# A change to a kernel

A Trainium2 kernel in raw Bass. Each change is traced through the code before it is run; then its result is given, and at the end why.

## The inputs

From the reference program:

~~~python
D_MODEL = 1024
BATCH = 1
SEQ = 1024
DEPTH = 2
HEAD_DIM = 64
Q_HEADS = 8
KV_HEADS = 2
GROUP = Q_HEADS // KV_HEADS
ATTN_WIDTH = Q_HEADS * HEAD_DIM
KV_WIDTH = KV_HEADS * HEAD_DIM
WINDOW = 128
BLOCK = 128
POOL_WIDTH = D_MODEL - ATTN_WIDTH
POOL_WINDOWS = (2, 4, 8, 16)
POOL_GROUPS = len(POOL_WINDOWS)
POOL_GC = POOL_WIDTH // POOL_GROUPS
EVEN_IN = ATTN_WIDTH + 2 * KV_WIDTH + ATTN_WIDTH + POOL_WIDTH + POOL_WIDTH
EVEN_MIX = ATTN_WIDTH + POOL_WIDTH
CONV_WIDTH = D_MODEL
CONV_K = 31
ODD_IN = 3 * CONV_WIDTH
EPS = 1e-6
NEG = -1e30
N_EVEN = (DEPTH + 1) // 2
N_ODD = DEPTH // 2
DEPTH_2 = 1
N_META = 16
D_MIX = D_MODEL
D_ATTN = D_MIX // 2
N_ATTN_HEADS = D_ATTN // HEAD_DIM
D_CONV = D_MIX - D_ATTN
N_CONV_GROUPS = D_CONV // HEAD_DIM
CONV_WIDTH_2 = 3
D_FF = 4 * D_MODEL
Q_BLOCK = 128
EPS_2 = 1e-5
NEG_INF = -1e30
D_IN_PROJ = 3 * D_ATTN + N_ATTN_HEADS + 3 * D_CONV
_drawn_inputs = setup_inputs
def setup_inputs(seed=0):
    out = dict(first_inputs(seed))
    for name, value in second_inputs(seed + 1).items():
        if name != "x":
            out[name + "_2"] = value
    return out
def setup_inputs(seed=0):
    import zlib
    import numpy as np
    out = dict(_drawn_inputs(seed))
    spreads = {}
    factors = {'a_sinks': 3.003,
     'c_ln_b': 3.596,
     'norm_mix_g_2': 3.249,
     'out_norm_g_2': 40.784,
     'norm_mlp_g_2': 12.432,
     'final_norm_g_2': 19.163}
    for name, (base, spread) in spreads.items():
        noise = np.random.default_rng([zlib.crc32(name.encode()), seed]).standard_normal(out[name].shape)
        drawn = base * np.exp(spread * noise) if base else spread * noise
        out[name] = __import__('jax').numpy.asarray(drawn.astype(out[name].dtype))
    for name, factor in factors.items():
        out[name] = (out[name] * factor).astype(out[name].dtype)
    return out
~~~

## The kernel

This version passes the check below. Parts that the changes do not touch are left out, as marked.

~~~python
from contextlib import ExitStack
import concourse.bass as bass
from concourse import mybir
ALU = mybir.AluOpType
ACT = mybir.ActivationFunctionType
AX = mybir.AxisListType
F32 = mybir.dt.float32
F32R = mybir.dt.float32r
BF16 = mybir.dt.bfloat16
I32 = mybir.dt.int32
P = 128
S = 1024
# ... lines 13 to 19 left out
META = 16
# ... lines 21 to 36 left out
FG = 4
# ... lines 38 to 51 left out
P_IN1A = len(WORDER)
WORDER += [C_IN1 + 3 * g + n for g in GLU_ORDER for n in (1, 0)]
P_IN1B = len(WORDER)
WORDER += [C_IN1 + 3 * g + n for g in GLU_ORDER[:5] for n in (1, 0)]
P_GATEA = len(WORDER)
WORDER += [C_IN1 + 3 * g + 2 for g in range(KD)]
P_IN1C = len(WORDER)
LAST_GLU = [(g, n) for g in GLU_ORDER[5:] for n in (1, 0)]
LAST_GLU[3], LAST_GLU[4] = LAST_GLU[4], LAST_GLU[3]
WORDER += [C_IN1 + 3 * g + n for g, n in LAST_GLU]
P_OUT1A = len(WORDER)
WORDER += list(range(C_OUT1, C_IN2))
P_GATEB = len(WORDER)
WORDER += [C_IN1 + 3 * g + 2 for g in range(KD)]
P_IN2A = len(WORDER)
WORDER += list(range(C_IN2, C_IN2 + 8))
P_OUT1B = len(WORDER)
WORDER += list(range(C_OUT1, C_IN2))
P_KA = len(WORDER)
WORDER += list(range(C_IN2 + 17, C_IN2 + 21))
P_IN2B = len(WORDER)
WORDER += list(range(C_IN2, C_IN2 + 8)) + list(range(C_IN2 + 17, C_IN2 + 21))
P_REST = len(WORDER)
REST = [*range(C_IN2 + 8, C_IN2 + 17), *range(C_IN2 + 21, C_IN2 + 25)]
WORDER += REST
P_OUT2 = len(WORDER)
OUT2 = (0, 4, 1, 5, 2, 6, 3, 7)
WORDER += [C_OUT2 + k for k in OUT2]
P_MLP = len(WORDER)
FF1 = [C_MLP + (f if f < FG else 2 * FG * (f // FG) - FG + f % FG) for f in range(NG * FG)]
FF2 = [C_MLP + (2 * FG * (f // FG + 1) if f // FG < NG - 1 else 2 * FG * NG - FG) + f % FG for f in range(NG * FG)]
assert sorted(FF1 + FF2) == list(range(C_MLP, C_END))
NP = NG * FG // 2
WORDER += [FF1[0], FF1[2]]
P_END = len(WORDER)
EARLY = ((0, 1), (1, 1), (0, 2), (1, 2))
PRODUCTS = list(EARLY) + [(n, q) for n in range(2) for q in (5, 6, 7, 4, 3)]
# ... lines 89 to 99 stand in the diff
HIGHS = [o for k in range(4) for o in ((0, k), (1, k), (0, k + 4))] + [(i, part) for i in (3, 2, 4) for part in range(2)]
LOWS = list(HIGHS)
# ... lines 102 to 107 stand in the diff
TILES += [(c // FG + (c % FG > 0), r) for c in range(1, NC) for r in ((6,), (0, 1), (2, 3), (4, 5))[c % FG]
          if c // FG + (c % FG > 0) < NG]
COPIES = [(0, 2), (1, 2)] + [(n, 1) for n in range(NP)]
JOBS = [(OUT0, k, 0) for k in range(KD)] + [(OUT0, k, 1) for k in range(KD)]
JOBS += [(n, g, 0) for g in GLU_ORDER for n in (N_B, N_A)]
JOBS += [(n, g, 1) for g in GLU_ORDER[:5] for n in (N_B, N_A)]
JOBS += [(N_G, g, 0) for g in range(KD)]
JOBS += [((N_A, N_B)[n], g, 1) for g, n in LAST_GLU]
JOBS += [(OUT1, k, 0) for k in range(KD)]
JOBS += [(N_G, g, 1) for g in range(KD)]
JOBS += [(IN2, c, 0) for c in range(8)]
JOBS += [(OUT1, k, 1) for k in range(KD)]
JOBS += [(IN2, c, 0) for c in range(17, 21)]
JOBS += [(IN2, c, 1) for c in (*range(8), *range(17, 21))]
JOB = {job: n for n, job in enumerate(JOBS)}
ADDS = [P_IN1A + n for n in range(10, 16)] + [P_IN1B + n for n in range(10)] + [P_GATEA + n for n in range(8)]
ADDS += [P_IN1C, P_IN1C + 1, P_IN1B + 4, P_IN1B + 7, P_GATEA + 1, P_GATEA + 4]
ADDS += [P_IN1C + n for n in range(3, 6)] + [P_OUT1A + n for n in range(8)] + [P_GATEB + n for n in range(8)]
ADDS += [P_IN2A + n for n in range(6)] + [P_OUT1A + 2, P_OUT1A + 5, P_GATEB + 1, P_GATEB + 3, P_GATEB + 5]
ADDS.sort()
assert len(ADDS) == 2 * (TAPS - 1) and ADDS[TAPS - 2] == P_IN1C + 1
USE0 = KD
USE = {C_IN0 + n: USE0 + i for i, n in enumerate(ORDER0)}
USE.update({c: USE0 + 18 + n for n, c in enumerate(REST)})
USE.update({C_OUT2 + n: USE0 + 18 + len(REST) + n for n in range(KD)})
USE_MLP = USE0 + 18 + len(REST) + KD
X_IN0, X_OUT0, X_IN1, X_OUT1, X_IN2, X_MLP = 0, (8, 16), (24, 32), (40, 56), (48, 64), 72
G_PRE0, G_POST0, G_PRE1, G_POST1, G_DWB, G_LNG, G_LNB, G_MIX, G_OUTN, G_MLP = range(10)
NGAIN = 10
NW = 3
N_PRE0, N_MLP = range(2)
H_POST0, H_PRE1, H_LN, H_POST1, H_MIX = range(5)
LA = LB = 264
SQ_BANK = {(0, H_POST0): 6, (0, H_PRE1): 6, (0, H_LN): 6, (0, H_POST1): 5, (0, H_MIX): 5,
           (1, H_POST0): 5, (1, H_PRE1): 6, (1, H_LN): 7, (1, H_POST1): 7, (1, H_MIX): 7}
ADD_BANK = {(0, H_POST0): 7, (1, H_POST0): 7, (0, H_POST1): 6, (1, H_POST1): 4}
# ... lines 144 to 158 left out
def build(nc, x, meta, weights, gains, taps, pool_w, pool_scale, conv_w, b_f, sinks, final_g, out):
    with ExitStack() as ctx:
# ... lines 161 to 171 left out
        X = fixed("X", [P, KD, S])
# ... lines 173 to 184 left out
        IDENT = fixed("IDENT", [P, P])
# ... lines 186 to 206 left out
        XTOK = at("XTOK", [P, NB, D], area)
# ... lines 208 to 223 left out
        TAPW = at("TAPW", [P, KD, TAPS], area + 74688)
# ... lines 225 to 248 left out
        PT2 = [at(f"PT2_{n}", [P, HALF], o) for n, o in enumerate((o_xh + 47104, o_s[0] + 8704, o_s[0] + 10752))]
# ... lines 250 to 259 left out
        XSH = at("XSH", [P, 4, HALF], o_xh, F32R)
        XSL = at("XSL", [P, 4, HALF], o_xh + 8192, F32R)
        XKH = at("XKH", [P, 4, S], o_xh + 16384, F32R)
# ... lines 263 to 291 left out
        OPR = [at(f"OPR{n}", [P, 2, HALF], o) for n, o in enumerate(o_op)]
        OPL = [at(f"OPL{n}", [P, 2, HALF], o, F32R) for n, o in enumerate(o_op)]
        OPH = [at(f"OPH{n}", [P, 2, HALF], o + 4096, F32R) for n, o in enumerate(o_op)]
        o_v = (area + 32768, area + 40960)
        VS = [at(f"VS{e}", [P, 4, 2, P], o) for e, o in enumerate(o_v)]
        VSL = [at(f"VSL{e}", [P, 4, 2, P], o, F32R) for e, o in enumerate(o_v)]
        VSH = [at(f"VSH{e}", [P, 4, 2, P], o + 4096, F32R) for e, o in enumerate(o_v)]
        o_acc = ([o_x + 4096 * n for n in range(4)], [o_x + 14336 + 4096 * n for n in range(4)],
                 [o_x + 28672, area + 24576, area + 28672, o_xh + 63488], [o_xh + 49152 + 4096 * n for n in range(4)])
        ACC = [[at(f"ACC{j}_{n}", [P, (S, S, S, HALF)[n]], o) for n, o in enumerate(o_acc[j])] for j in range(FG)]
# ... lines 302 to 305 left out
        PS = ctx.enter_context(nc.psum_tensor("PS", [P, 8 * HALF], F32))
# ... lines 307 to 314 left out
        def bank(b, n=1):
# ... lines 316 to 327 left out
        evacuated = sem("evacuated")
# ... lines 329 to 335 left out
        n_wide = sem("n_wide")
# ... lines 337 to 428 left out
        ff_took = sem("ff_took")
        ff_copied = sem("ff_copied")
# ... lines 431 to 433 left out
        stored = [sem(f"stored{n}") for n in range(4)]
# ... lines 435 to 454 left out
        MAXES = {}
        for c in range(1, PAIRS):
            for t in range(2 * NB):
                MAXES[2 * PER_HEAD * (c - 1) + 8 + t + t // NB] = (2 * c + t // NB, t % NB)
        TURNS = {2 * PER_HEAD * (c - 1) + n: 2 * c + e for c in range(1, PAIRS) for e, n in ((0, 16), (1, 25))}
        W_DONE = [(psum_full, USE0 + c + 1) for c in range(P_OUT0[0])]
        n = 0
        for p in range(P_OUT0[0], P_REST):
            n += 1
            W_DONE.append((half_full, n))
        n = USE0 + 18
        for p in range(P_REST, P_MLP):
            n += 1
            W_DONE.append((psum_full, n))
        assert n == USE_MLP
        C1 = (P_MLP % NW, (P_MLP + 1) % NW)
        C2 = (P_MLP + 2) % NW
        V = (C1[0], C2, C1[1])
        def c1_count(n):
            return 16 * len(range(C1[n % 2], P_END, NW)) + 16 * (n // 2)
        def c2_slot(n):
            return C2 if n % 2 == 0 else NW
        def c2_count(n):
            return 16 * (n // 2 + 1) + (16 * len(range(C2, P_END, NW)) if n % 2 == 0 else 0)
        def v_count(i):
            u = V[i % 3]
            ff1 = NP // 2 if u == C2 else NP // 2 - 1
            return 16 * (len(range(u, P_END, NW)) + ff1 + i // 3 + 1)
        def w_low(*which):
            return P_END + W_LOWS.index(which) + 1
        def x_high(*which):
            return X_MLP + HIGHS.index(which) + 1
        def x_low(*which):
            return X_MLP + LOWS.index(which) + 1
        BANKS = ({1: 2, 2: 2, 5: 4, 3: 4, 6: 5, 7: 6, 4: 6}, {1: 3, 2: 3, 5: 1, 3: 1, 6: 7, 7: 0, 4: 0})
        def product_bank(n, q):
# ... lines 491 to 500 stand in the diff
            return ACC[j][n][:, half * HALF:(half + 1) * HALF]
        def op_slot(g, r):
            return (7 * g + r) % 12
        def op_in(r):
            return x_in[2 + r] if r < 6 else sa_in[0]
        def op_count(g, r):
            return (16 if r < 6 else 8 * NP) + 16 * (g + 1)
        def v_blocks(t, i):
            return t[:, V[i % 3], :].rearrange("p (e a b m) -> p e a b m", e=2, a=2, b=2)
        def rows_of(n, q):
            return R11B[:] if q == 0 and n % 2 else STAGE[:, q, :]
        def highs_done(i, a):
            return i + 1 if i < 7 else 7 + 2 * (i - 7) + a + 1
        def lows_done(i):
            return i + 1 if i < 7 else 7 + 2 * (i - 6)
        def tiles_at(c):
            gr = c // FG + (c % FG > 0)
            return [(gr, r) for r in ((6,), (0, 1), (2, 3), (4, 5))[c % FG] if gr < NG]
        T_OUT = len(SUMS)
        H_OUT = len(SUMS) + 4 * NP
        S_OUT = 4 * NP
        TAKES = len(TAKEN)
        def c2_raw(n):
            return WRAW[:, C2, :] if n % 2 == 0 else WRAW3[:]
        def c2_high(n):
            return WH[:, C2, HALF:] if n % 2 == 0 else WH3[:, HALF:]
        def c2_low(n):
            return WL[:, C2, HALF:] if n % 2 == 0 else WL3[:, HALF:]
        def rows(t, halves=slice(0, 4)):
            return t[:, halves, :].rearrange("p a b -> p (a b)")
        def tokens(h):
            return slice(h * HALF, (h + 1) * HALF)
        def conv_out(h):
            return slice(0, HALF) if h == 0 else slice(TAPS - 1 + HALF, TAPS - 1 + S)
        def taps_of(h):
            return [*range(1, TAPS), 0] if h == 0 else list(range(TAPS))
# ... lines 537 to 561 left out
        def _(sp):
# ... lines 563 to 672 left out
            sp.wait_ge(psum_full, USE_MLP)
# ... lines 674 to 678 left out
            sp.wait_ge(t_sum, SUMS.index((3, 3)) + 1)
# ... lines 680 to 691 left out
            def load_op(gr, r):
                if gr >= 1:
                    sp.wait_ge(a_hi, highs_done(TILES.index((gr - 1, r)), 0))
                sp.dma_start(OPR[op_slot(gr, r)][:], AD[gr, r]).then_inc(op_in(r), 16)
            def kept(gr):
                for q in (0, 2, 3):
                    sp.wait_ge(stored[q], 16 * (2 * gr + 2))
                sp.wait_ge(stored[1], 64 * (2 * gr + 2))
# ... lines 700 to 703 left out
            def load_h(m):
# ... lines 705 to 707 left out
                sp.wait_ge(ff_took, TOOK[NP - 1, R12])
# ... lines 709 to 737 left out
            for i in range(3, NC):
# ... lines 739 to 745 left out
                if i % FG == 2 and gr >= 2 and gr < NG:
                    kept(gr)
                    for r in range(5):
                        made_v(FG * (gr - 2) + 3, ORDER[r + 2])
# ... lines 750 to 754 left out
            for b in range(NB):
                sp.wait_ge(o_ready, b + 1)
                sp.dma_start(out[b * P:(b + 1) * P, :], OT[:, b % 4, :]).then_inc(stored[b % 4], 16)
            for n in range(4):
                sp.wait_ge(stored[n], (64 if n == 1 else 16) * NP + 16 * (NB // 4))
        @block.gpsimd
        def _(pool):
# ... lines 762 to 837 left out
            def add_tap(n):
# ... lines 839 to 843 left out
                g.tensor_tensor(dst, SSUMH[1], SQH[:, 1, i % 2, :], ALU.add).then_inc(tap_added, 1)
# ... lines 845 to 865 left out
            def sums(n):
# ... lines 867 to 869 left out
                if n == 1:
                    pool.wait_ge(x_kept, 16 * (4 + 2 * KD))
                    pool.wait_ge(t_sum, SUMS.index((3, 3)) + 1)
                g.tensor_tensor(t[:, 0, :], c2[:, 0:HALF], c2[:, HALF:], ALU.add).then_inc(ff_sum, 1)
# ... lines 874 to 888 left out
            for p in range(P_END):
# ... lines 890 to 892 left out
                for n, q in enumerate(ADDS):
                    if q == p:
                        add_tap(n)
                for b in BUILT.get(p, ()):
# ... lines 897 to 921 left out
            pool.wait_ge(psum_full, USE_MLP)
# ... lines 923 to 947 left out
            def sums_v(i):
# ... lines 949 to 956 left out
                g.tensor_tensor(t[:, 0], raw[:, 1, :, 0, :], raw[:, 1, :, 1, :], ALU.add).then_inc(ff_sum, 1)
# ... lines 958 to 985 left out
            for i in range(2, NC):
                if i + 1 < NC:
                    high_v(i + 1)
                sums_v(i)
            for j in range(FG - 1):
                pool.wait_ge(evacuated, accumulated(NC - FG + j, 2))
                g.tensor_tensor(acc(j, 2), acc(j, 2), acc(j, 1), ALU.add).then_inc(ff_sum, 1)
                pool.wait_ge(evacuated, accumulated(NC - FG + j, 3))
                pool.wait_ge(ff_took, TAKES + 5 * j + 4)
                g.tensor_tensor(acc(j, 3), acc(j, 3), acc(j, 6), ALU.add).then_inc(ff_sum, 1)
        @block.tensor
        def _(pe):
            full = Signal(psum_full)
            def transposes_in():
                pe.wait_ge(consts, 2)
                for b in range(NB):
# ... lines 1002 to 1004 left out
                    for k in range(KD):
                        last = nc.tensor.transpose(slot(b)[:, k * P:(k + 1) * P], XTOK[:, b, k * P:(k + 1) * P], IDENT[:])
                    full.by(last)
            def three(dst, wh, wl, xh, xl, first, last, cols=None):
                for n, (w, v) in enumerate(((wh, xh), (wh, xl), (wl, xh))):
                    for a, b in cols or ((0, HALF), (HALF, S)):
                        m = nc.tensor.matmul(dst[:, a:b], w, v[:, a:b], start=first and n == 0,
                                             stop=last and n == 2)
                return m
            def chunk(p, x_ready, meta=False, hooks=None):
# ... lines 1015 to 1019 left out
                for k in range(KD):
                    for hook in (hooks or {}).get(k, ()):
# ... lines 1022 to 1103 left out
            def block0():
# ... lines 1105 to 1112 left out
                def pool_mix(g):
                    if g == 0:
                        pe.wait_ge(evacuated, USE0 + 18)
                    elif g == 1:
                        pe.wait_ge(s0_max, UNITS0)
                    elif g == 2:
# ... lines 1119 to 1198 left out
            def mean1(h, first, end):
                for i in range(first, end):
# ... lines 1201 to 1203 left out
                    elif (c, h) in TAP_GROUPS:
                        pe.wait_ge(group_ready, TAP_GROUPS.index((c, h)) + 1)
                    else:
                        pe.wait_ge(cf_ready[h], CONV_GROUPS[h].index(c) + 1)
# ... lines 1208 to 1232 left out
            def out0():
# ... lines 1234 to 1236 left out
                for k in range(KD):
                    hooks = {0: ((4, lambda: half_sum(0, H_POST0)),), 4: ((5, lambda: half_sum(0, H_PRE1)),)}.get(k, ())
# ... lines 1239 to 1243 left out
            def in1():
                for i in range(2 * KD):
                    hooks = {0: ((4, lambda: half_sum(1, H_POST0)),),
                             4: ((5, lambda: half_sum(1, H_PRE1)),)}.get(i, ())
# ... lines 1248 to 1261 left out
                for i in range(6):
                    hooks = {3: ((4, lambda: half_sum(0, H_LN)),), 4: ((2, lambda: half_wide(0, H_LN)),)}.get(i, ())
                    half_job(P_IN1C + i, ((N_A, N_B)[LAST_GLU[i][1]], LAST_GLU[i][0], 1), None, hooks)
            def out1_in2():
                for k in range(KD):
                    half_job(P_OUT1A + k, (OUT1, k, 0), X_OUT1[0] if k == 0 else None)
                for k in range(KD):
                    hooks = {0: ((6, lambda: half_sum(0, H_POST1)),), 1: ((2, lambda: half_wide(0, H_POST1)),),
                             4: ((1, lambda: half_sum(0, H_MIX)),), 5: ((1, lambda: half_wide(0, H_MIX)),)}.get(k, ())
# ... lines 1271 to 1283 left out
                for c in range(4):
                    hooks = {0: ((6, lambda: half_sum(1, H_POST1)),), 3: ((KD + 1, lambda: half_sum(1, H_MIX)),)}.get(c, ())
# ... lines 1286 to 1289 left out
                for i, c in enumerate((*range(8), *range(17, 21))):
# ... lines 1291 to 1332 left out
            def scores(n):
                h, half, tiles, width, first, last = unit2(n)
# ... lines 1335 to 1354 left out
            def values(n):
                h, half, tiles, width, first, last = unit2(n)
# ... lines 1357 to 1364 left out
                for j, q0, a, w in tiles:
                    keys = min(P, L - P * j)
                    m = nc.tensor.matmul(o[:, q0 - half * HALF:q0 - half * HALF + w],
                                         VX[0:keys, j, c, HD * e:HD * e + P], PT2[n % 3][0:keys, a:a + w],
                                         start=first and j == 0, stop=last and j == tiles[-1][0],
# ... lines 1370 to 1426 left out
            def product(n, q):
                e = n % 2
                if q == 1:
                    if n < 2:
                        pe.wait_ge(w_ready, P_MLP + n + 1)
                        pe.wait_ge(evacuated, USE_MLP - 1)
                    else:
                        pe.wait_ge(w_ready, w_low(1, n))
                        took(n - 2, R11)
                    w, x = (WH[:, C1[e], 0:HALF], WL[:, C1[e], 0:HALF]), (XSH[:], XSL[:])
                elif q == 2:
                    if n < 2:
                        pe.wait_ge(evacuated, USE_MLP)
                    else:
                        pe.wait_ge(ff_copied, COPIES.index((n, 1)) + 1)
                    w = (WH[:, C1[e], HALF:], WL[:, C1[e], HALF:])
                    x = (XKH[:, :, 0:HALF], XKL[:, :, 0:HALF])
                elif q == 5:
                    pe.wait_ge(ws_ready, 2 * n + 1)
                    if n == 1:
                        took(1, R11)
                    elif n >= 2:
                        took(n - 2, C12)
                        took(n - 2, R12)
                    w, x = (WSH[e][:, 0, :], WSL[e][:, 0, :]), (TH[1][:], TL[1][:])
                elif q == 6:
                    if n >= 2:
                        took(n - 2, R22)
                    w, x = (WSH[e][:, 1, :], WSL[e][:, 1, :]), (TH[2][:], TL[2][:])
                elif q == 7:
                    pe.wait_ge(ws_ready, 2 * n + 2)
                    if n == 0:
                        pe.wait_ge(n_rb, N_MLP + 1)
                    if n == 1:
                        took(0, R11)
                    if n >= 2:
                        took(n - 2, R21)
                    w, x = (WSH[e][:, 2, :], WSL[e][:, 2, :]), (TH[3][:], TL[3][:])
                elif q == 4:
                    pe.wait_ge(w_ready, w_low(2, n))
                    took(n, U3)
                    w, x = (c2_high(n), c2_low(n)), (TH[4][:], TL[4][:])
                else:
                    took(n, C22)
                    w = (WSH[e][:, 3, :], WSL[e][:, 3, :])
                    x = (XKH[:, :, HALF:], XKL[:, :, HALF:])
                new = q in (1, 5, 6, 7) or (n < 2 and q == 2)
                dst = product_bank(n, q)
                for k in range(4):
                    if n == 0:
                        if q == 1:
                            pe.wait_ge(x_split, x_low(0, k))
                        elif q == 2:
                            pe.wait_ge(x_split, x_low(0, 4 + k))
                        elif q == 5:
                            pe.wait_ge(x_split, x_low(1, k))
                        elif q in (4, 6, 7):
                            pe.wait_ge(x_split, x_low({6: 2, 7: 3, 4: 4}[q], k // 2))
                    c = slice(k * P, (k + 1) * P)
                    for i, (a, b) in enumerate(((w[0], x[0]), (w[0], x[1]), (w[1], x[0]))):
                        m = nc.tensor.matmul(dst, a[:, c], b[:, k, :], start=new and k == 0 and i == 0,
                                             stop=k == 3 and i == 2, skip_group_check=True)
                m.then_inc(ff_made, 1)
            def mlp():
                for i, (n, q) in enumerate(PRODUCTS):
                    product(n, q)
                    if i == len(EARLY) - 2:
                        norm_sum(N_MLP, RB)
# ... lines 1495 to 1501 stand in the diff
                r = ORDER.index(q)
                pe.wait_ge(w_ready, w_low(0, 4 * c + {1: 0, 5: 1, 6: 1, 7: 2, 2: 2, 4: 3, 3: 3}[q]))
                if c % FG == 0:
                    pe.wait_ge(a_split, lows_done(TILES.index((gr, r))))
                if c >= 1:
                    pe.wait_ge(evacuated, accumulated(c - 1, q))
                elif q in (1, 5, 6):
                    took(NP - 2, R12)
                else:
                    took(NP - 1, R11 if q == 7 else R12)
                x = op_slot(gr, r)
                for a in range(2):
                    if q in (1, 2, 4):
                        block_ = {1: (0, 0), 2: (0, 1), 4: (1, 1)}[q]
                        w0 = (block_[0] * FG + 2 * a + block_[1]) * P
                        wh, wl = WH[:, u, w0:w0 + P], WL[:, u, w0:w0 + P]
                    else:
                        n = {5: 0, 6: 1, 7: 2, 3: 3}[q]
                        wh, wl = VSH[e][:, n, a, :], VSL[e][:, n, a, :]
                    m = three(bank(BANK2[q]), wh, wl, OPH[x][:, a, :], OPL[x][:, a, :], a == 0, a == 1, ((0, HALF),))
                m.then_inc(ff_made, 1)
            def turn_out():
                for b in range(NB):
                    if b == 0:
                        pe.wait_ge(ff_took, TAKES + 5 * (FG - 1) + 4)
                        pe.wait_ge(ff_sum, S_OUT + 4 * NC + 2 * (FG - 1))
                    if b == 3:
                        pe.wait_ge(evacuated, accumulated(NC - 1, 3))
                    if b == 4:
                        pe.wait_ge(ff_took, TAKES + 5 * (FG - 1) + 7)
                    if b >= 4:
                        pe.wait_ge(o_ready, b - 3)
                    for k in range(KD):
                        q = ((2, 3), (4, 5))[k % 2][b // 4]
                        m = nc.tensor.transpose(out_slot(b)[:, k * P:(k + 1) * P],
                                                acc(k // 2, q)[:, b % 4 * P:(b % 4 + 1) * P], IDENT[:])
                    m.then_inc(turned, 1)
            transposes_in()
            for c in range(14):
                chunk(c, X_IN0, hooks={3: (lambda: norm_sum(N_PRE0),), 6: (lambda: norm_wide(N_PRE0),)} if c == 2 else None)
            block0()
            out0()
            in1()
            out1_in2()
            for n in range(4):
                for b in ((0, 1), (2, 3), (), ())[n]:
                    wait_freed(pe, JOBS[len(JOBS) - 4 + (b - len(JOBS)) % 4])
                chunk(P_REST + n, X_IN2[1])
            heads_conv(0)
            chunk(P_REST + 4, X_IN2[1], True)
            heads_conv(1)
            for n in range(4):
                chunk(P_REST + 5 + n, X_IN2[1], True)
                if n == 0:
                    heads_conv(2)
                else:
                    for t in range(3):
                        value_turn(3 * (n - 1) + t)
                if n == 1:
                    heads_conv(3)
            def tile(h, i):
                return lambda: max_tile(h, i)
            chunk(P_REST + 9, X_IN2[1])
            for t in range(9, 12):
                value_turn(t)
            chunk(P_REST + 10, X_IN2[1])
            chunk(P_REST + 11, X_IN2[1], hooks={k: (tile(0, k),) for k in range(KD)})
# ... lines 1569 to 1583 left out
        def _(act):
            for t, src in ((GAINS, gains), (PSCALE, pool_scale), (CONVW, conv_w), (BF, b_f),
                           (SINKS, sinks), (PW, pool_w)):
                act.dma_start(t[:], src).then_inc(small_in, 16)
# ... lines 1588 to 1590 left out
            def hi(k, src, gain):
                nc.scalar.activation(XH[:, k, :], src, ACT.Copy, scale=GAINS[:, gain, k:k + 1]).then_inc(x_hi, 1)
            def half_hi(h, k, src):
                nc.scalar.activation(XH[:, k, tokens(h)], src, ACT.Copy).then_inc(x_hi, 1)
            def half_square(h, e, k, src):
# ... lines 1596 to 1600 left out
                nc.scalar.activation(dst, src, ACT.Square).then_inc(h_squared[h], 1)
# ... lines 1602 to 1605 left out
            def square(n, k, src, sq=SQ):
# ... lines 1607 to 1610 left out
                nc.scalar.activation(sq[:, k % 2, :], src, ACT.Square).then_inc(squared, 1)
# ... lines 1612 to 1850 left out
            def value_taken(n):
# ... lines 1852 to 1855 left out
                if g < 2:
                    out = VX[:, 4 * g:4 * g + 4, c, :].rearrange("p a (b d) -> p a b d", b=3)[:, :, 0:3:2, :]
                    src = bank(6 + n % 2).rearrange("p (a b d) -> p a b d", a=4, b=2)
                else:
                    out = VX[0:META, NB, c, :].rearrange("p (b d) -> p b d", b=3)[:, 0:3:2, :]
                    src = bank(6 + n % 2)[0:META, 0:P].rearrange("p (b d) -> p b d", b=2)
                nc.scalar.activation(out, src, ACT.Copy).then_inc(v2_taken, 1)
# ... lines 1863 to 1899 left out
            def weights_of(n):
                h, half, tiles, width, first, last = unit2(n)
# ... lines 1902 to 1959 left out
            def gained_hi(k):
                act.wait_ge(t_sum, SUMS.index((1, k)) + 1)
                nc.scalar.activation(TH[1][:, k, :], TS[1][:, k, :], ACT.Copy).then_inc(x_hi, 1)
            for i, k in enumerate(OUT2):
                act.wait_ge(evacuated, USE[C_OUT2 + i] + 1)
                act.dma_start(HKEPT[:, k, :], X[:, k, :]).then_inc(x_kept, 16)
                dst, src = (XSH[:, k, :], X[:, k, 0:HALF]) if k < 4 else (XKH[:, k - 4, :], X[:, k, :])
                nc.scalar.activation(dst, src, ACT.Copy, scale=GAINS[:, G_MLP, k:k + 1]).then_inc(x_hi, 1)
# ... lines 1968 to 1977 left out
            act.wait_ge(psum_full, USE_MLP)
            def sums_hi(i):
                for part in range(2):
                    act.wait_ge(t_sum, SUMS.index((i, 2 * part + 1)) + 1)
# ... lines 1982 to 1990 left out
            def copied(n, q):
# ... lines 1992 to 1994 left out
                else:
                    if n == 0:
                        act.wait_ge(n_wide, N_MLP + 1)
                    else:
                        act.wait_ge(ff_took, TOOK[n - 1, C12])
                    dst = SUM2[:]
                nc.scalar.copy(dst, product_bank(n, q)).then_inc(ff_copied, 1)
            def square_kept(n, t):
# ... lines 2003 to 2005 left out
                if t != R12:
                    act.wait_ge(squared, KD * (N_MLP + 1) + SQUARED.index((n, t)) + 1)
                    act.dma_start(AD[n // 2, {R11: 0, R21: 4, R22: 6}[t]][:, n % 2, :], rows_of(n, q)).then_inc(stored[q], 16)
            def sums_kept(n):
                for i, (r, t) in enumerate(((3, TOUT[3][:]), (1, STAGE[:, 1, :]), (2, TOUT[2][:]), (5, TOUT[4][:]))):
                    act.wait_ge(t_sum, T_OUT + 4 * n + i + 1)
                    act.dma_start(AD[n // 2, r][:, n % 2, :], t).then_inc(stored[1], 16)
            def tile_hi(gr, r):
                i, x = TILES.index((gr, r)), op_slot(gr, r)
# ... lines 2015 to 2017 left out
                else:
                    nc.scalar.activation(OPH[x][:], OPR[x][:], ACT.Copy).then_inc(x_hi, 1)
                    for a in range(2):
                        if (i, a) == (7, 0):
                            act.wait_ge(ff_took, TOOK[NP - 2, R12])
# ... lines 2023 to 2038 left out
            for n, t in SQUARED:
                if t == R22 and n >= 1:
# ... lines 2041 to 2043 left out
                if t == R22 and n >= 1:
                    sums_kept(n - 1)
                if (n, t) == (NP - 1, R22):
                    sums_v_hi(0)
                    tile_hi(0, 0)
                if (n, t) == (NP - 1, R11):
                    tile_hi(0, 1)
                if (n, t) == (NP - 1, R21):
                    tile_hi(0, 2)
                    tile_hi(0, 3)
                if (n, t) == (NP - 1, R12):
# ... lines 2055 to 2060 left out
            for c in range(1, NC):
                if c + 1 < NC:
# ... lines 2063 to 2076 left out
        def _(dve):
            def then(ins):
                dve.wait_ge(step.sem, step.by(ins))
            def lo(x_ready, k, src, gain):
                dve.wait_ge(x_hi, x_ready + k + 1)
                v.scalar_tensor_tensor(out=XL[:, k, :], in0=src, scalar=GAINS[:, gain, k:k + 1], in1=XH[:, k, :].bitcast(F32),
                                       op0=ALU.mult, op1=ALU.subtract).then_inc(x_split, 1)
            def half_lo(h, x_ready, k, src):
                dve.wait_ge(x_hi, x_ready[h] + k + 1)
                v.tensor_tensor(XL[:, k, tokens(h)], src, XH[:, k, tokens(h)].bitcast(F32),
                                ALU.subtract).then_inc(x_split, 1)
            def half_add(h, e, k):
# ... lines 2089 to 2092 left out
                v.tensor_tensor(so_far if k < KD - 1 else SSUMH[h], so_far, SQH[:, h, k % 2, :],
                                ALU.add).then_inc(h_added[h], 1)
# ... lines 2095 to 2097 left out
            def add_square(n, k, sq=SQ, ssum=SSUM):
# ... lines 2099 to 2103 left out
                v.tensor_tensor(ssum[:], sq[:, 0, :] if k == 1 else ssum[:], sq[:, k % 2, :],
                                ALU.add).then_inc(sq_added, 1)
# ... lines 2106 to 2131 left out
            def windows(g):
# ... lines 2133 to 2135 left out
                for lvl in range(g + 1):
                    sh = 1 << lvl
                    then(v.tensor_tensor(PAD[1 - a][:, 16:], PAD[a][:, 16:], PAD[a][:, 16 - sh:16 + S - sh], ALU.add))
# ... lines 2139 to 2165 left out
            def maxima0(t):
# ... lines 2167 to 2174 left out
                for j in range(GROUP):
                    ins = v.tensor_tensor_reduce(SS0[:, t % 2, j, k0:], slot(0)[:, j * 2 * P + k0:(j + 1) * 2 * P],
                                                 BIAS[:, half * GROUP + j, k0:], QK_SCALE, -3e38, ALU.add, ALU.max,
# ... lines 2178 to 2184 left out
            def output0(t):
# ... lines 2186 to 2190 left out
                then(v.tensor_tensor(den, SMALL[:, 16 + 4 * (t % 4):20 + 4 * (t % 4)],
                                     SMALL[:, 32 + 4 * (t % 4):36 + 4 * (t % 4)], ALU.add))
# ... lines 2193 to 2229 left out
            def add_output(h, stage, e, gain, ks):
                if stage == OUT0:
                    dve.wait_ge(x_back, 16 * KD)
                for k in ks:
# ... lines 2234 to 2242 left out
                    v.tensor_tensor(x_, x_, scaled, ALU.add).then_inc(h_new[h], 1)
# ... lines 2244 to 2265 left out
            def conv(h, g, first=0, end=TAPS):
                acc = bank(7)
                for i in range(first, end):
                    j = taps_of(h)[i]
                    src, tap = G1[:, g, h * HALF + j:(h + 1) * HALF + j], TAPW[:, g, j:j + 1]
                    if i == 0:
                        wait_freed(dve, (N_A, g, h))
                        dve.wait_ge(x_split, X_IN1[1] + KD)
                        then(v.tensor_scalar(acc, src, tap, GAINS[:, G_DWB, g:g + 1], ALU.mult, ALU.add))
                    elif i < TAPS - 1:
                        then(v.scalar_tensor_tensor(out=acc, in0=src, scalar=tap, in1=acc, op0=ALU.mult, op1=ALU.add))
                    else:
                        v.scalar_tensor_tensor(out=src, in0=src, scalar=tap, in1=acc, op0=ALU.mult,
                                               op1=ALU.add).then_inc(cf_ready[h], 1)
                        dve.wait_ge(cf_ready[h], CONV_GROUPS[h].index(g) + 1)
            def mids(h, between=None):
                dve.wait_ge(mu_sum, h + 1)
                for k in range(KD):
# ... lines 2284 to 2286 left out
                    v.scalar_tensor_tensor(out=y, in0=bank(5), scalar=-1.0 / D, in1=y, op0=ALU.mult,
                                           op1=ALU.add).then_inc(cf_mid[h], 1)
# ... lines 2289 to 2418 left out
            def take_long(c, dst, add=None):
# ... lines 2420 to 2422 left out
                if add is None:
                    then(v.tensor_copy(dst[:, 0:MA], a))
                    v.tensor_copy(dst[:, MA:], b).then_inc(evacuated, 1)
                else:
                    then(v.tensor_scalar(dst[:, 0:MA], a, add, None, ALU.add))
                    v.tensor_scalar(dst[:, MA:], b, add, None, ALU.add).then_inc(evacuated, 1)
# ... lines 2429 to 2434 left out
            for c in range(4):
# ... lines 2436 to 2439 left out
                for j in (1, 2):
                    then(v.scalar_tensor_tensor(out=t, in0=CU[:, c, META - 2 + j:L - 2 + j], scalar=CONVW[:, c, j:j + 1],
                                                in1=t, op0=ALU.mult, op1=ALU.add))
# ... lines 2443 to 2458 left out
            then(v.tensor_tensor_scan(e, z, z, 0.0, ALU.add, ALU.min))
# ... lines 2460 to 2463 left out
            for c in range(4):
# ... lines 2465 to 2467 left out
                elif c == 1:
                    dve.wait_ge(cum_kept, 32)
                elif c >= 2:
# ... lines 2471 to 2588 left out
            def operand_lo(k):
                dve.wait_ge(x_hi, x_high(0, k))
                dst, src, high = ((XSL[:, k, :], X[:, k, 0:HALF], XSH[:, k, :]) if k < 4 else
                                  (XKL[:, k - 4, :], X[:, k, :], XKH[:, k - 4, :]))
                v.scalar_tensor_tensor(out=dst, in0=src, scalar=GAINS[:, G_MLP, k:k + 1], in1=high.bitcast(F32),
# ... lines 2594 to 2597 left out
            def second(k):
                dve.wait_ge(t_sum, SUMS.index((3, k)) + 1)
                v.tensor_tensor(TS[2][:, k, :], TS[3][:, k, :], X[:, k, 0:HALF], ALU.add).then_inc(t_sum, 1)
            def fourth(k):
                dve.wait_ge(t_sum, SUMS.index((2, k)) + 1)
# ... lines 2603 to 2607 left out
            def add_mlp_square(i):
# ... lines 2609 to 2611 left out
                v.tensor_tensor(RB[:], RB[:], bank(4, 2), ALU.add).then_inc(sq_added, 1)
            def sums_lo(i):
                for part in range(2):
                    two = slice(2 * part, 2 * part + 2)
                    dve.wait_ge(x_hi, x_high(i, part))
                    dve.wait_ge(t_sum, len(SUMS) if i != 3 else SUMS.index((2, 3)) + 1)
                    v.tensor_tensor(TL[i][:, two, :], TS[i][:, two, :], TH[i][:, two, :].bitcast(F32),
                                    ALU.subtract).then_inc(x_split, 1)
            for i, k in enumerate(OUT2):
# ... lines 2621 to 2624 left out
                v.tensor_tensor(X[:, k, :], X[:, k, :], slot(use), ALU.add).then_inc(evacuated, 1)
# ... lines 2626 to 2635 left out
                elif i < KD - 1:
# ... lines 2637 to 2647 left out
            sums_lo(4)
            def take_product(n, t):
                def took(t):
                    dve.wait_ge(ff_took, TOOK[n, t])
                def made(q):
                    dve.wait_ge(ff_made, MADE[n, q])
                def from_bank(q):
                    return product_bank(n, q)
                if t == U2:
                    made(6)
                    dve.wait_ge(ff_copied, COPIES.index((n, 1)) + 1)
                    ins = v.tensor_tensor(SUM2[:], SUM2[:], from_bank(6), ALU.add)
                elif t == U3:
                    made(7)
                    took(U2)
                    if n == 0:
                        dve.wait_ge(x_kept, 16 * (4 + 2 * KD))
                    ins = v.tensor_tensor(SUM3[:], SUM2[:], from_bank(7), ALU.add)
                elif t == C22:
                    made(5)
                    took(U3)
                    ins = v.tensor_tensor(from_bank(6), SUM3[:], from_bank(5), ALU.add)
                elif t == C11:
                    dve.wait_ge(ff_copied, COPIES.index((n, 2)) + 1)
                    ins = v.tensor_tensor(from_bank(2), STAGE[:, n, :], bank(BANKS[n][1]), ALU.add)
                elif t == C21:
                    made(4)
                    ins = v.tensor_tensor(from_bank(4), SUM2[:], from_bank(4), ALU.add)
                elif t == C12:
                    made(3)
                    ins = v.tensor_tensor(from_bank(3), SUM2[:], from_bank(3), ALU.add)
                else:
                    q = QUARTER[t]
                    if t == R11:
                        made(2)
                        if n < 2:
# ... lines 2684 to 2691 stand in the diff
                ins.then_inc(ff_took, 1)
            def sums_out(n):
                r11, r12, r21, r22 = (rows_of(n, q) for q in range(4))
                dve.wait_ge(squared, KD * (N_MLP + 1) + SQUARED.index((n, R12)) + 1)
                if n >= 1:
                    dve.wait_ge(stored[1], 64 * n)
                v.tensor_tensor(TOUT[3][:], r22, r12, ALU.subtract).then_inc(t_sum, 1)
                dve.wait_ge(t_sum, T_OUT + 4 * n + 1)
                v.tensor_tensor(r12, r12, r11, ALU.subtract).then_inc(t_sum, 1)
                v.tensor_tensor(TOUT[2][:], TOUT[3][:], r11, ALU.add).then_inc(t_sum, 1)
                dve.wait_ge(t_sum, T_OUT + 4 * n + 3)
                v.tensor_tensor(TOUT[4][:], r21, TOUT[2][:], ALU.subtract).then_inc(t_sum, 1)
            def tile_lo(gr, r):
                i, x = TILES.index((gr, r)), op_slot(gr, r)
                if gr == 0:
                    dve.wait_ge(a_hi, highs_done(i, 0))
                    v.tensor_tensor(OPL[x][:], OPR[x][:], OPH[x][:].bitcast(F32), ALU.subtract).then_inc(a_split, 1)
                else:
                    for a in range(2):
                        dve.wait_ge(a_hi, highs_done(i, a))
                        v.tensor_tensor(OPL[x][:, a, :], bank(LOW_BANK), OPH[x][:, a, :].bitcast(F32),
# ... lines 2713 to 2732 stand in the diff
                q = (2, 4, 5, 3, 3)[n]
                dve.wait_ge(x_in[t], 16 + 16 * (2 * j + (1 if n < 2 else 2)))
                dve.wait_ge(evacuated, accumulated(m + FG, 3))
                if n == 4:
                    dve.wait_ge(t_sum, H_OUT + m)
                v.tensor_tensor(acc(j, q), acc(j, q), HT[t][:], ALU.subtract if n == 3 else ALU.add).then_inc(t_sum, 1)
            def combined(j, *steps):
# ... lines 2740 to 2746 stand in the diff
            for n, t in TAKEN:
                if n == NP - 1 and t in (R22, R11, C21, C12):
                    tile_lo(0, (R22, R11, C21, C12).index(t))
                take_product(n, t)
                if t == R12 and n < NP - 1:
                    sums_out(n)
            tile_lo(0, 4)
            tile_lo(0, 5)
            for c in range(NC):
# ... lines 2756 to 2761 stand in the diff
                accumulate(c, 1)
                if last:
                    combined(j, 0, 1)
                if tiles[1:] and j < 3:
                    tile_lo(*tiles[1])
# ... lines 2767 to 2783 stand in the diff
                r = SMALL[:, 80:81]
                if b >= 1:
                    dve.wait_ge(o_ready, b)
                then(v.reciprocal(r, SMALL[:, 78 + b % 2:79 + b % 2]))
                if b >= 4:
                    dve.wait_ge(stored[b % 4], (64 if b % 4 == 1 else 16) * NP + 16 * (b // 4))
                v.scalar_tensor_tensor(out=OT[:, b % 4, :], in0=out_slot(b), scalar=r, in1=GFIN[:],
                                       op0=ALU.mult, op1=ALU.mult).then_inc(o_ready, 1)
def _stream(np, w):
    n = w.shape[1] // P
    return w.reshape(KD, P, n, P).transpose(2, 1, 0, 3).reshape(n, P, D)
def _columns(np, v):
    return v.reshape(-1, P).T
def kernel(**inputs):
    import numpy as np
    import concourse.bacc as bacc
    from concourse.bass_utils import run_bass_kernel_spmd
    a = {k: np.asarray(v) for k, v in inputs.items()}
    w = a["a_w_in"][0]
    q = w[:, 0:512].reshape(D, 2, GROUP, HD).transpose(0, 2, 1, 3).reshape(D, 512)
    k, v, ga, u, gb = w[:, 512:640], w[:, 640:768], w[:, 768:1280], w[:, 1280:1792], w[:, 1792:2304]
    parts = [_stream(np, m) for m in (q, k, v, u, gb, ga, a["ab_w_out"][0])]
    w = a["c_w_in"][0].reshape(D, 3, KD, P).transpose(0, 2, 1, 3).reshape(D, 3 * D)
    parts += [_stream(np, w), _stream(np, a["c_w_out"][0])]
    w = a["w_in_2"][0]
    q, k, v, f, b, c, u = (w[:, 0:512], w[:, 512:1024], w[:, 1024:1536], w[:, 1536:1544], w[:, 1544:2056],
                           w[:, 2056:2568], w[:, 2568:3080])
    cu = np.stack([c.reshape(D, 4, P), u.reshape(D, 4, P)], 2).reshape(D, D)
    fp = np.concatenate([f, np.zeros((D, P - HEADS), f.dtype)], 1)
    parts += [_stream(np, m) for m in (cu, b, fp, v, k, q, a["w_out_2"][0])]
    w1 = _stream(np, a["w_ff1_2"][0])
    w2 = a["w_ff2_2"][0].reshape(NG, FG, P, FG, 2, P).transpose(0, 3, 2, 4, 1, 5).reshape(NG, FG, P, D)
    parts.append(w1[0:FG])
    for g in range(NG - 1):
        parts += [w1[(g + 1) * FG:(g + 2) * FG], w2[g]]
    parts.append(w2[NG - 1])
# ... lines 2820 to 2844 left out
~~~

## The check

Each version is built for the chip and then run in the instruction-level simulator with its race detector on. The run must end, and the outputs must be finite and agree with the reference within bounds. A version can fail by a data race, a semaphore race, a deadlock, NaN or inf, wrong values, a read of memory that it has not written, or a refusal by the build. The simulator fills memory that was never written with NaN and refuses most reads of bytes that still belong to an earlier tile.

## Change 1, to the kernel above

~~~diff
--- before.py
+++ after.py
@@ -89,11 +89,11 @@
 PRODUCTS += [(n, q) for n in range(2, NP) for q in (1, 5, 6, 7, 2, 4, 3)]
 MADE = {product: i + 1 for i, product in enumerate(PRODUCTS)}
 U2, U3, C22, R22, C11, R11, C21, R21, C12, R12 = range(10)
-TAKEN = [(0, t) for t in (U2, U3, C22, R22, C11, R11, C21, R21)] + [(1, C11), (1, R11), (0, C12), (0, R12)]
+TAKEN = [(n, t) for n in range(2) for t in (C11, R11)] + [(0, t) for t in (U2, U3, C22, R22, C21, R21, C12, R12)]
 TAKEN += [(1, t) for t in (U2, U3, C22, R22, C21, R21, C12, R12)]
 TAKEN += [(n, t) for n in range(2, NP) for t in (U2, U3, C22, R22, R11, C21, R21, C12, R12)]
 TOOK = {taken: i + 1 for i, taken in enumerate(TAKEN)}
-SQUARED = [(0, R22), (0, R11), (0, R21), (1, R11), (0, R12)] + [(1, t) for t in (R22, R21, R12)]
+SQUARED = [(0, R11), (1, R11), (0, R22), (0, R21), (0, R12)] + [(1, t) for t in (R22, R21, R12)]
 SQUARED += [(n, t) for n in range(2, NP) for t in (R22, R11, R21, R12)]
 QUARTER = {R11: 0, R12: 1, R21: 2, R22: 3}
 SUMS = [(i, k) for k in range(4) for i in (1, 3, 2, 4)]
@@ -102,6 +102,7 @@
 W_LOWS = [(2, 0), (2, 1), (1, 2), (1, 3)] + [o for n in range(2, NP) for o in ((1, n), (2, n)) if o not in ((1, 2), (1, 3))]
 W_LOWS += [(0, i) for i in range(4 * NG * FG)]
 ORDER = (1, 5, 6, 7, 2, 4, 3)
+LAST = (1, 6, 7, 2, 4, 5, 3)
 PAIRED = ((1, 5), (6, 7), (2, 4), (3,))
 NC = NG * FG
 TILES = [(0, r) for r in range(7)]
@@ -491,10 +492,14 @@
             return bank((0, 1)[n] if n < 2 and q == 2 else BANKS[n % 2][q])
         BANK2 = {1: 4, 5: 5, 6: 2, 7: 3, 2: 0, 4: 1, 3: 7}
         LOW_BANK = 6
+        def order_at(c):
+            return LAST if c == NC - 1 else ORDER
+        def paired_at(c):
+            return ((1,), (6, 7), (2, 4), (5,), (3,)) if c == NC - 1 else PAIRED
         def made2(c, q):
-            return len(PRODUCTS) + 7 * c + ORDER.index(q) + 1
+            return len(PRODUCTS) + 7 * c + order_at(c).index(q) + 1
         def accumulated(c, q):
-            return USE_MLP + 4 * c + next(i for i, qs in enumerate(PAIRED) if q in qs) + 1
+            return USE_MLP + 4 * c + next(i for i, qs in enumerate(paired_at(c)) if q in qs) + 1
         def acc(j, q):
             n = next(i for i, qs in enumerate(PAIRED) if q in qs)
             half = PAIRED[n].index(q)
@@ -1495,7 +1500,7 @@
                     if (n, q) == (0, 5):
                         norm_wide(N_MLP)
                 for c in range(NC):
-                    for q in ORDER:
+                    for q in order_at(c):
                         product_v(c, q)
             def product_v(c, q):
                 gr, e, u = c // FG, c % 2, V[c % 3]
@@ -2684,8 +2689,9 @@
                             took(C11)
                     else:
                         took({R22: C22, R21: C21, R12: C12}[t])
+                    if n >= (2 if t == R11 else 1):
+                        dve.wait_ge(stored[q], (64 if q == 1 else 16) * n)
                     if n >= 1:
-                        dve.wait_ge(stored[q], (64 if q == 1 else 16) * n)
                         dve.wait_ge(t_sum, T_OUT + 4 * (n - 1 if t == R11 else n))
                     ins = v.scalar_tensor_tensor(out=rows_of(n, q), in0=from_bank({R11: 2, R22: 6, R21: 4, R12: 3}[t]),
                                                  scalar=0.0, in1=RB[:, tokens(q % 2)], op0=ALU.max, op1=ALU.mult)
@@ -2713,20 +2719,21 @@
                                         ALU.subtract).then_inc(a_split, 1)
             def accumulate(c, n):
                 j = c % FG
-                qs = PAIRED[n]
+                qs = paired_at(c)[n]
                 dve.wait_ge(ff_made, made2(c, qs[-1]))
                 src = bank(BANK2[qs[0]], len(qs))
+                dst = acc(j, qs[0]) if len(qs) == 1 else ACC[j][next(i for i, p in enumerate(PAIRED) if p == qs)][:]
                 if c < FG:
                     if (c, n) == (2, 0):
                         dve.wait_ge(stored[1], 64 * NP)
                         for q in (0, 2, 3):
                             dve.wait_ge(stored[q], 16 * NP)
-                    v.tensor_copy(ACC[j][n][:], src).then_inc(evacuated, 1)
+                    v.tensor_copy(dst, src).then_inc(evacuated, 1)
                 else:
                     dve.wait_ge(evacuated, accumulated(c - FG, qs[0]))
                     if c > FG:
                         dve.wait_ge(t_sum, H_OUT + min(c - FG, 20))
-                    v.tensor_tensor(ACC[j][n][:], ACC[j][n][:], src, ALU.add).then_inc(evacuated, 1)
+                    v.tensor_tensor(dst, dst, src, ALU.add).then_inc(evacuated, 1)
             def residual(m):
                 j, n = m // 5, m % 5
                 t = (0, 1, 0, 0, 1)[n]
@@ -2740,7 +2747,7 @@
                 for n in steps:
                     dst, a, b, after = ((6, 6, 1, 0), (7, 7, 6, 1), (2, 2, 1, 0), (4, 4, 7, 2), (6, 6, 5, 2), (5, 5, 7, 3),
                                         (3, 3, 6, 5))[n]
-                    dve.wait_ge(evacuated, accumulated(NC - FG + j, {0: 6, 1: 6, 6: 3}.get(n, 2)))
+                    dve.wait_ge(evacuated, accumulated(NC - FG + j, (6, 6, 2, 4, 5 if j == FG - 1 else 2, 5 if j == FG - 1 else 2, 3)[n]))
                     if after:
                         dve.wait_ge(ff_took, TAKES + 5 * j + after + (j == FG - 1 and n >= 3))
                     v.tensor_tensor(acc(j, dst), acc(j, a), acc(j, b), ALU.add).then_inc(ff_took, 1)
@@ -2756,6 +2763,8 @@
                 tiles = tiles_at(c) if c else [(0, 6)]
                 last = c >= NC - FG
                 j = c % FG
+                if c == NC - 1:
+                    break
                 accumulate(c, 0)
                 if tiles:
                     tile_lo(*tiles[0])
@@ -2767,17 +2776,22 @@
                 accumulate(c, 2)
                 if tiles[1:] and j == 3:
                     tile_lo(*tiles[1])
-                if last and j < FG - 1:
+                if last:
                     combined(j, 3, 4, 5)
-                elif last:
-                    combined(j, 2, 3, 4, 5)
                 accumulate(c, 3)
-                if c == NC - 1:
-                    combined(j, 6)
                 if c == 0:
                     sums_out(NP - 1)
                 if 0 <= c - FG < 20:
                     residual(c - FG)
+            accumulate(NC - 1, 0)
+            accumulate(NC - 1, 1)
+            combined(FG - 1, 0, 1)
+            accumulate(NC - 1, 2)
+            combined(FG - 1, 2, 3)
+            accumulate(NC - 1, 3)
+            combined(FG - 1, 4, 5)
+            accumulate(NC - 1, 4)
+            combined(FG - 1, 6)
             dve.wait_ge(small_in, 16 * 7)
             for b in range(NB):
                 dve.wait_ge(mo_root, 1 + b + 1)
~~~

### Trace

1. The diff, hunk by hunk.
 - TAKEN: the early pairs (C11, R11) of n=0 and n=1 move to the front, and `ff_took` counts move with them.
 - SQUARED: `(0, R11), (1, R11)` come first, changing `squared` counts.
 - LAST = (1, 6, 7, 2, 4, 5, 3): product order for the last chunk.
 - `order_at`, `paired_at`: these change `made2` and `accumulated` for c = NC-1, with five groups there instead of four.
 - `mlp`: PE issues the last chunk in LAST order, on banks BANK2.
 - `take_product`: R11 waits on `stored[q]` only from n=2.
 - `accumulate`: single-quantity groups write `acc(j, qs[0])`.
 - `combined`: new `evacuated` thresholds.
 - DVE loop: breaks at c = NC-1, and a hand-written tail follows.

2. TAKEN counts. New: (0,C11)=1, (0,R11)=2, (1,C11)=3, (1,R11)=4, (0,U2)=5, U3=6, C22=7, R22=8, C21=9, R21=10, C12=11, R12=12. The old list also ended n=0's R12 at 12, so every n=1 entry other than C11 and R11, and all of n≥2, keeps its number. PE looks these up through `took`, so product (1,5) waits for 4 and (1,7) for 2.

3. Can the new order lock up? C11(0) needs `ff_copied` 1, and R11(0) needs `made(2)` for (0,2), PRODUCTS entry 3. These come from EARLY, which needs no take. PE then runs (0,5), (0,6), (0,7). Product (0,4) waits for U3=6, and U3 needs only (0,7), the copy of (0,1) and `x_kept`. Product (1,5) waits for 4, already earlier. ACT's first square is now (0,R11), TOOK 2. The copy of (0,1) had to come before the old first square (0,R22), so it is not behind anything new. No cycle in the printed lines.

4. Banks and rows of the moved takes. C11(n) writes bank 0 or 1 from STAGE[:, n, :] and bank 2 or 3. R11(0) writes STAGE[:,0], already read by C11(0), with `took(C11)` before it. R11(1) writes R11B. (0,R12) writes STAGE[:,1] only after (1,C11), count 3, and it waits for count 11. PE reuses bank 1 at (1,5) after took(1,R11), and bank 0 at (1,7) after took(0,R11). These are ordered.

5. Is RB ready for R11(0)? Formerly the first RB read, R22(0), came after `made(7)`, and PE's (0,7) waits for `n_rb`. R11(0) now waits only for `made(2)` and C11. The instruction that fills RB is in left-out DVE or ACT lines. If DVE fills it before the loop, FIFO order plus the C11 wait covers it; if ACT does, it may be exposed. The same holds for R11B's address against `x_kept`, awaited in U3(0). Both remain open.

6. The dropped store wait: (1,R11) used to wait for stored[0] ≥ 16. R11B is not the source of (0,R11)'s store, which is STAGE[:,0], and this is R11B's first take. From n=2, stored[0] ≥ 32 covers both rows. The `t_sum` wait stays at T_OUT for n=1. Nothing breaks here beyond the open address.

7. Last chunk on PE, c=31 (NC = 32). `product_v` keeps r = ORDER.index(q), so operand tiles match. Its waits on `accumulated(30, q)` use PAIRED. For q=5, bank 5 was read by accumulate(30,0), which is group index 0. The weight thresholds go 0,1,2,2,3,1,3 in LAST order; all are produced by another engine, so going back is harmless.

8. DVE tail. accumulate(31,0): qs=(1,), bank 4, dst acc(3,1). (31,1): (6,7), banks 2 and 3, dst ACC[3][1]. (31,2): (2,4), banks 0 and 1, ACC[3][2]. (31,3): (5,), bank 5, dst acc(3,5), the second half of ACC[3][0]. (31,4): (3,), bank 7. Shapes agree: 1024 columns for pairs, 512 for singles. `evacuated` becomes USE_MLP+125 to +129, one each. Prior-value waits use accumulated(27, qs[0]), with PAIRED numbering, correct.

9. Steps of `combined` for j=3 in order 0,1 | 2,3 | 4,5 | 6 give counts TAKES+15+1 to +7. Step 2 (acc2 += acc1) has `evacuated` threshold q=2. Step 3 (acc4 += acc7) waits count 3 and q=4. Step 4 (acc6 += acc5) waits for q=5, +128, just accumulated. Step 5 waits count 4. Step 6 waits count 6 and q=3. For j<3 the thresholds are q=6, 6, 4 and 2, equivalent to before since 2 and 4 share a group. The `break` skips c=31's tile_lo and residual: tiles_at(31) has gr = 8, not < NG, and residual needs c-FG < 20, while 27 is not. No loss.

10. Who relied on the old position of the q=5 read? The consumer is `turn_out`. For b=0, PE waits `ff_took, TAKES + 5*(FG-1) + 4`, which is step 3 of j=3, and Pool's `ff_sum`. It waits for `accumulated(NC-1, 3)` only at b=3, and at b≥4 for `o_ready`. For data, b<4 transposes acc 2 and 4, both final at step 3. The data reads are good.

11. What about the banks being overwritten? Each out_slot is 1024 fp32 columns, two 2 KiB banks. From b=4 PE waits `o_ready >= b-3`, so four slots rotate and take all eight banks. The body of `out_slot` is left out, but bank 7 holds q=3, whose evacuation is awaited at b=3, so bank 7 (which can be contiguous only with bank 6) belongs to b=3. The other six banks, 0 to 5, go to b=0, 1 and 2, so bank 5 is written at b≤2, probably b=2 as banks 4-5.

12. In the old code step 3 followed accumulate(31,0), which read banks 4 and 5 together, and so count +4 implied that bank 5 was free. Now the DVE order is accumulate 0, 1, steps 0, 1, accumulate 2, steps 2, 3, and only then accumulate(31,3), the read of bank 5. Count +4 is raised before that read. Does any other wait of PE before b=3 cover it? b=1 and b=2 have none. Pool's `ff_sum` waits concern j=0..2, chunks 28 to 30, with `ff_took` at most TAKES+14. None depends on evacuated ≥ USE_MLP+128. `made2(31,5)` orders PE's product before the DVE read, not the read before PE's next write.

13. So the transposes for the slot with bank 5 and the DVE `tensor_tensor` reading `bank(5)` are unordered. The Trainium skill's PSUM page says that TensorE writing while VectorE reads one bank and quadrant is a collision, and that banks must be guarded by semaphore. Sixteen transposes for b=0 and b=1 may delay the write in time, yet no wait makes the order; a detector over semaphores flags it.

14. Weighing. Takes, counts, shapes and the final sums close. RB and R11B stay undecided because the lines are left out, and would also be races. The firm fault is PE reusing bank 5 in `turn_out` without waiting for accumulate(31,3), since the moved q=5 read is no longer implied by `ff_took` +4. Values would probably come out right by timing, and no deadlock is visible. The forecast is a data race on PSUM.

Verdict before the run: it fails with a data race (chance of passing: 12 in 100).

### Result

The version failed with a data race.

~~~text
PsumBankConflict: PSUM bank conflict (core 0): DVE READ(PS) and the earlier Activation READ(PS) both use PSUM bank 2, partitions 0-31, and nothing orders them: the earlier instruction is Activation instruction #681 and engine DVE is only synchronized with Activation instructions through #680.
Prior Instruction I-15483 : ACT TensorCopy wait:S[n_wide]>=2 out=[dt.float32@SUM2_158_set:[[512, 128], [1, 512]]] in=[dt.float32@PS_set+1024:[[4096, 128], [1, 512]]]  update:S[ff_copied]++1
Current Instruction I-19286 : DVE TensorTensor wait:S[ff_copied]>=1 out=[dt.float32@PS_set:[[4096, 128], [1, 512]]] in=[dt.float32@STAGE_147_set:[[2048, 128], [1, 512]], dt.float32@PS_set+1024:[[4096, 128], [1, 512]]] op=AluOpType.add  update:S[ff_took]++1
~~~

## Trying a fix

The message sets DVE's C11 take of pair 0 against ACT instruction #681. Both read PS+1024, which is bank 2, `BANKS[0][1]`. The ACT copy waits for `n_wide` 2, so it is `copied(0, 1)`, third in `COPIES`. The take waits only for `COPIES.index((0, 2)) + 1`, which is 1. Formerly U2(0) stood first and waited for `ff_copied` 3; the new head of `TAKEN` removes that cover. C11(0) must therefore wait for 3. C11(1) must not wait likewise, since copy (1, 1) itself waits for C12(0) and is already ordered after it. Two more covers may have been lost by the same move: R11 no longer follows U3(0), hence perhaps neither `n_rb` nor `x_kept`. Steps 11 to 13 found a third, bank 5 in `turn_out`, which likely belongs to b=2.

~~~diff
--- before.py
+++ after.py
@@ -1531,4 +1531,6 @@
                         pe.wait_ge(ff_took, TAKES + 5 * (FG - 1) + 4)
                         pe.wait_ge(ff_sum, S_OUT + 4 * NC + 2 * (FG - 1))
+                    if b == 2:
+                        pe.wait_ge(evacuated, accumulated(NC - 1, 5))
                     if b == 3:
                         pe.wait_ge(evacuated, accumulated(NC - 1, 3))
@@ -2674,5 +2676,5 @@
                     ins = v.tensor_tensor(from_bank(6), SUM3[:], from_bank(5), ALU.add)
                 elif t == C11:
-                    dve.wait_ge(ff_copied, COPIES.index((n, 2)) + 1)
+                    dve.wait_ge(ff_copied, COPIES.index((0, 1) if n == 0 else (n, 2)) + 1)
                     ins = v.tensor_tensor(from_bank(2), STAGE[:, n, :], bank(BANKS[n][1]), ALU.add)
                 elif t == C21:
@@ -2688,4 +2690,6 @@
                         if n < 2:
                             took(C11)
+                            dve.wait_ge(n_rb, N_MLP + 1)
+                            dve.wait_ge(x_kept, 16 * (4 + 2 * KD))
                     else:
                         took({R22: C22, R21: C21, R12: C12}[t])
~~~

The copy of (0, 1) depended on no take when U2(0) was first, so waiting for it at C11(0) should close no cycle. The `n_rb` and `x_kept` waits likewise only move earlier. The early pairs still lead the list, and the last chunk keeps its order. The chief risk is the left-out `out_slot`: if bank 5 belongs to b=0 or b=1, a PSUM conflict remains. An address of `R11B` shared with a later reader is another risk. Chance of passing: 66 in 100.

The patched version passed the check.

The run confirms the three hunks together; the version was not run on a chip. The wait for count 3 cures the reported conflict and gives up starting C11(0) before ACT's copy of (0,1). The `n_rb` and `x_kept` waits guess at left-out lines and may be more order than needed. The wait at b=2 rests on a guess at `out_slot`. The try counts bank 5 as a third cover lost by the same move, which is wrong: the order of the last chunk changed there, not the head of `TAKEN`.

## Why change 1 failed

The rule is on the Trainium skill's PSUM page: two engines in one bank and quadrant collide, reads against reads included. A semaphore has to order them, by bank and not by address.

Before the change `(0, U2)` stood first on DVE with `COPIES.index((n, 1)) + 1` = 3, and `U3`, `C22`, `R22` and `C11` followed it. That wait protected the read in the passing kernel.

If the reads overlap, the chip raises `PSUM_COLLISION` and can return wrong data.

The trace in hindsight. The forecast of a data race on PSUM was right, but for another place: steps 12 and 13 decided it on bank 5 in `turn_out`.

Step 4, "These are ordered", is false for bank 2, where C11(0) waited for count 1 and ACT's read is count 3. Step 14, "Takes, counts, shapes and the final sums close", fails for the same pair.

Steps 11 to 13 rest on the left-out body of `out_slot`, and no run showed that fault. The patched version waits for `accumulated(NC - 1, 5)` at b=2, which agrees with step 11's "probably b=2" without proving it. Step 5's doubts about RB and R11B are not settled by the runs: the patched version passed with waits for both in R11, and the run of change 1, without those in R11, ended at C11(0), before R11(0). The `stored[0]` wait of step 6 stays dropped in the patched version, which passed.

To carry over. When a take is moved ahead of others on one engine, list each wait that its old predecessors made, and check every other engine's access to the PSUM banks it touches, reads against reads included.
